# A change to a kernel

A Trainium2 kernel in raw Bass. Each change is traced through the code before it is run; then its result is given, and at the end why.

## The inputs

From the reference program:

~~~python
D_MODEL = 1024
BATCH = 1
SEQ = 512
DEPTH = 1
DEC_BATCH = 8
DEC_SEQ = 4
PAST_LEN = 4096
PAGE_SIZE = 128
S5_WIDTH = D_MODEL // 2
S5_GROUP = 16
S5_GROUPS = S5_WIDTH // S5_GROUP
S5_STATE = 64
CONV_WIDTH = D_MODEL // 2
CONV_K = 31
N_MEM = 256
XA_HEADS = 4
XA_HEAD_DIM = D_MODEL // 8
XA_WIDTH = XA_HEADS * XA_HEAD_DIM
N_BRANCH = 3
IN_WIDTH = S5_WIDTH + 2 * CONV_WIDTH + XA_WIDTH + N_BRANCH * D_MODEL
PEER_HEADS = 8
PEER_NKEYS = 128
PEER_N_EXPERTS = PEER_NKEYS * PEER_NKEYS
PEER_KEY_DIM = D_MODEL // 4
PEER_HALF = PEER_KEY_DIM // 2
PEER_TOPK = 16
PEER_BLOCK = 256
RMS_EPS = 1e-6
LN_EPS = 1e-5
kernel_name = 'hybrid_s5_conformer_memxattn_peer_step'
~~~

The reference program's inputs, by name, type and shape:

~~~text
x_prompt: float32 [1, 512, 1024]
x_sample: float32 [8, 4, 1024]
mem_prompt: float32 [1, 256, 1024]
state_ssm_re: float32 [1, 8, 32, 64]
state_ssm_im: float32 [1, 8, 32, 64]
state_conv: float32 [1, 8, 30, 512]
cache_mem_k: float32 [1, 8, 256, 4, 128]
cache_mem_v: float32 [1, 8, 256, 4, 128]
norm1_g: float32 [1, 1024]
w_in: float32 [1, 1024, 5120]
b_in: float32 [1, 5120]
s5_log_dt: float32 [1, 32]
s5_a_re: float32 [1, 32, 64]
s5_a_im: float32 [1, 32, 64]
s5_b_re: float32 [1, 32, 64, 16]
s5_b_im: float32 [1, 32, 64, 16]
s5_c_re: float32 [1, 32, 16, 64]
s5_c_im: float32 [1, 32, 16, 64]
s5_d: float32 [1, 32, 16]
s5_glu_w: float32 [1, 512, 512]
s5_glu_b: float32 [1, 512]
w_s5_proj: float32 [1, 512, 1024]
conv_dw_w: float32 [1, 31, 512]
conv_dw_b: float32 [1, 512]
conv_ln_g: float32 [1, 512]
conv_ln_b: float32 [1, 512]
w_conv_proj: float32 [1, 512, 1024]
mem_norm_g: float32 [1, 1024]
w_mem_k: float32 [1, 1024, 512]
w_mem_v: float32 [1, 1024, 512]
w_xa_proj: float32 [1, 512, 1024]
w_out: float32 [1, 1024, 1024]
norm2_g: float32 [1, 1024]
peer_w_q: float32 [1, 1024, 2048]
peer_sub_keys: float32 [1, 2, 128, 128]
peer_u: float32 [1, 16384, 1024]
peer_v: float32 [1, 16384, 1024]
final_norm_g: float32 [1024]
~~~

## The kernel

This version passes the check below. Parts that the changes do not touch are left out, as marked.

~~~python
from contextlib import ExitStack
import concourse.bass as bass
from concourse import mybir
F32 = mybir.dt.float32
I32 = mybir.dt.int32
U32 = mybir.dt.uint32
ALU = mybir.AluOpType
ACT = mybir.ActivationFunctionType
AX = mybir.AxisListType
P = 128
D = 1024
KD = D // P
HALF = 512 // P
# ... lines 14 to 28 left out
MEM = 256
# ... lines 30 to 104 left out
EXPERTS = ([(t, h) for t in range(3) for h in range(PH)] + [(4, 0), (4, 1)] + [(3, h) for h in range(PH)])
NJ = len(EXPERTS)
BLOCKS = [range(lo, hi) for lo, hi in ((0, 4), (4, 8), (8, 12), (12, 16), (16, 20), (20, 24), (24, 26), (26, 30),
                                       (30, NJ - 1), (NJ - 1, NJ))]
BLOCK_OF = {n: b for b, jobs in enumerate(BLOCKS) for n in jobs}
SPLIT = 10
def whole(n, j):
    return EXPERTS[n][0] == TILES or (n == NJ - 1 and j >= SPLIT)
def block_of(n, j):
    return BLOCK_OF[n] - int(n == NJ - 1 and j < SPLIT)
def vector_rows(n):
    return (15,) if n == NJ - 1 else ()
def groups_of(n):
    ends = (4, 8, 12, 16) if n < NJ - 1 else (4, 8, 10, 11, 12, 13, 14, 15, 16)
    return [range(lo, hi) for lo, hi in zip((0,) + ends, ends)]
GROUPS = [(n, r) for n in range(NJ) for r in groups_of(n)]
# ... lines 121 to 123 left out
for _n in range(NJ):
# ... lines 125 to 144 left out
def hybrid_step(nc, a, o):
    ctx = ExitStack()
    with ctx:
        def sem(name):
            return ctx.enter_context(nc.semaphore(name))
        R = 10496
# ... lines 151 to 191 left out
        memT = at(R + 24576, KD, MEM)
# ... lines 193 to 220 left out
        B8 = at(SM + 84, 2, G)
        A4 = at(SM + 148, G)
        B4 = at(SM + 180, G)
        dve_t = at(SM + 212, 2, 64)
        A64 = at(SM + 472, 2, G)
        B64 = at(SM + 536, 2, G)
        rcol = at(SM + 600, 2)
        mcol = at(SM + 634, 2)
        mx_b, nmx_b, asum_b, ars_b = (at(SM + 602 + 8 * i, 4, 2) for i in range(4))
        kT_b = at(22912, HEADS, MEM)
        vm_b = at(23936, 896), at(38144, P)
        def values_b(m, h):
            n = 512 * m + P * h
            return vm_b[0][:, n:n + P] if n < 896 else vm_b[1]
        def shares_b(b):
            return (qT, cact)[b][:, 0:2, 0:FIRST]
        h2sq = at(30976, KD, FIRST)
        xbT = at(44728, KD, FIRST)
        late_w = at(0, 4, 1024)
        kept_w = at(33024, 4, 1024)
        qbuf = at(4096, 2, 2, RQ)
        gsg_b = at(22912, 2, 3, REST)
        merged_b = at(44728, KD, REST)
        h2T_b = at(47032, KD, REST)
        h2sq_b = at(38328, KD, RQ)
        rcol_b = at(SM + 634, 3)
        xbT_b = at(6144, KD, RQ)
        ytile = at(6144, D)
        gf = at(23808, D)
        rings = at(12544, 4, 2 * D), at(24832, RING - 4, 2 * D)
        diag = at(37120, DIAGS, P)
        def row(g):
            i = g % RING
            return rings[0][:, i, :] if i < 4 else rings[1][:, i - 4, :]
        def xb(t):
            return at(10496 + 1024 * t if t < 2 else 38328 + 1024 * (t - 2), D)
        def h2(t):
            return at(42680 + 1024 * t if t < 2 else 20736 + 1024 * (t - 2), D)
        def sc(n):
            if n < 24:
                start = (6144 + 544 * n if n < 4 else 20736 + 544 * (n - 4) if n < 8 else 6144 + 544 * (n - 4) if n < 10
                         else 41592 + 544 * (n - 10) if n < 12 else 5632 + 256 * (n - 12) if n < 14
                         else 6144 + 544 * (n - 8) if n < 16 else 47032 + 256 * (n - 16))
            else:
                start = 9664 + 544 * (n - 24) if n < 26 else 44728 + 256 * (n - 26)
            return at(start, 2, P)
        S0 = 49440
        idx = at(S0, 8, TOPK).bitcast(U32)
        weight = at(S0 + 128, 8, TOPK)
        dots = at(S0 + 256, 2, TOPK)
        gel = at(S0 + 288, 2, TOPK)
        cv = at(S0 + 320, 4, TOPK)
        ce = at(S0 + 384, 4, TOPK)
        gate = ce
        esum = at(S0 + 448, 4)
        ers = at(S0 + 452, 4)
        tv = at(S0 + 456, 2, TOPK)
        tif = at(S0 + 488, 2, TOPK)
        tiu = at(S0 + 520, 2, TOPK).bitcast(U32)
        ciu = at(S0 + 552, TOPK).bitcast(U32)
        hlu = at(S0 + 568, 2, TOPK).bitcast(U32)
        hlf = at(S0 + 600, 2, TOPK)
        i12 = at(S0 + 632, 2, TOPK)
        top = at(S0 + 664, 1)
        cand = at(S0 + 672, 16, 16)
        eq = at(S0 + 928, 16, 16)
        Q0 = 50720
        fold = at(Q0 + 192, 32)
        fold64 = at(SM + 640, 64)
        fss, frs = at(Q0 + 226, 1), at(Q0 + 227, 1)
        fss_b = at(Q0 + 224, 1)
        iota16 = at(Q0 + 228, TOPK)
        def c(name, i=0, n=1):
            s = COLS[name][0] + i
            return const[:, s:s + n]
        consts_in, s5_in, x_in, mem_in, h0_in = (sem(n) for n in ("consts_in", "s5_in", "x_in", "mem_in", "h0_in"))
        w_in = [sem(f"w_in{i}") for i in range(WS)]
        full = [sem(f"full{i}") for i in range(4)]
        free = [sem(f"free{i}") for i in range(4)]
        made = sem("made")
# ... lines 301 to 306 stand in the diff
            "ain_history_in", "ain_ok", "conv_out", "mem_out", "state_out"))
        t_zero, t_in = sem("t_zero"), sem("t_in")
        us_zero, ubuf_ok, u_ok, scan_ok, ybuf_ok, y_in = (sem(n) for n in (
            "us_zero", "ubuf_ok", "u_in_chunks", "scan_ok", "ybuf_ok", "y_in"))
        max_ok, p_ok, exp_ok = (sem(n) for n in ("max_ok", "p_ok", "samples_exp_ok"))
        swapped_in, q_zero, q_masked, p_zero, p_masked, first_q_out = (sem(n) for n in (
            "swapped_states_in", "q_zero", "q_masked", "p_zero", "p_masked", "first_query_out"))
        p_half = sem("first_half_masked")
        chunks_ok = sem("chunks_added")
        half_routed = sem("half_routed")
        kv_copied, bmax_ok, bp_ok = sem("memory_copied"), sem("late_max_ok"), sem("late_shares_ok")
        cin = [sem(f"cache_in{i}") for i in range(3)]
        c_used = [sem(f"cache_used{i}") for i in range(3)]
        zz_ok, zg_ok, lnx_ok, lsq_ok, lr_ok, cact_ok = (sem(n) for n in (
            "zz_ok", "zg_ok", "lnx_ok", "lsq_ok", "lr_ok", "cact_ok"))
        merged_ok, x2_in, h2T_ok, h2sq_ok, square_sums, rcol_ok, xbT_ok, first_q, gf_in, iota_ok = (sem(n) for n in (
            "merged_ok", "x2_in", "h2T_ok", "h2sq_ok", "square_sums", "rcol_ok", "xbT_ok", "first_query", "gf_in", "iota_ok"))
        h2sq_added = sem("h2sq_added")
        routed, cdiff, cexp = (sem(n) for n in ("routed", "cdiff", "cexp"))
        row_in = [sem(f"row_in{i}") for i in range(RING)]
        u_used, gel_ok, w_ok, diag_ok, gate_ok = (sem(n) for n in ("u_used", "gel_ok", "w_ok", "diag_ok", "gate_ok"))
        v_used = [sem("v_used_by_pe"), sem("v_used_by_dve")]
        slot_free = sem("slot_free")
        acc_step, acc_ok, fsq_ok, fms_ok, frt_ok, yt_ok, yt_out = (sem(n) for n in (
            "acc_step", "acc_ok", "fsq_ok", "fms_ok", "frt_ok", "yt_ok", "yt_out"))
        bank_full = [sem(f"bank_full{i}") for i in range(4)]
        bank_free = [sem(f"bank_free{i}") for i in range(4)]
        late_in = [sem(f"late_w_in{i}") for i in range(4)]
        kept_in = [sem(f"kept_w_in{i}") for i in range(4)]
        x2b_in, mergeb_ok, h2sqb_ok, h2rb_ok, rcolb_ok, xbTb_ok = (sem(n) for n in (
            "x2b_in", "mergeb_ok", "h2sqb_ok", "h2rb_ok", "rcolb_ok", "xbTb_ok"))
        block = ctx.enter_context(nc.Block())
        def pair(name):
            return pairs[JOB[name][0]]
        def filled(eng, name):
            p, n = JOB[name]
            eng.wait_ge(full[p], n + 1)
            return pairs[p]
        def emptied(eng, name):
            p, n = JOB[name]
            eng.wait_ge(free[p], n + 1)
        def drained(name):
            return free[JOB[name][0]]
        def bank(name):
            i = BANK[name][0]
            return pairs[2 + i // 2][:, i % 2, :]
        def bank_filled(eng, name):
            i, n = BANK[name]
            eng.wait_ge(bank_full[i], n + 1)
            return bank(name)
        def bank_emptied(eng, name):
            i, n = BANK[name]
            eng.wait_ge(bank_free[i], n + 1)
        def bank_drained(name):
            return bank_free[BANK[name][0]]
        def flat(p, n=TOK):
            return p.rearrange("p a b -> p (a b)")[:, 0:n]
        def two(p):
            return p[:, :, 0:HT]
        def one_bank(p):
            return p[:, 0, 0:FIRST]
        def grouped(p, lo, hi):
            return [p[:, i // 7, 72 * (i % 7):72 * (i % 7) + 72] for i in range(hi - lo)]
        def halves(v):
            return v.rearrange("p (a b) -> p a b", a=2)
        def utq(j):
            v = ut[:, j, :]
            return (v[:, 0:SEQ].rearrange("p (j c) -> p j c", j=L),
                    v[:, SEQ:].rearrange("p (t b) -> p t b", t=NT))
# ... lines 376 to 382 stand in the diff
                    before = LOADED_BEFORE[name]
                    sp.wait_ge(full[before % 4], before // 4 + 1)
                sp.dma_start(wring[:, s, 0:k * P], src).then_inc(w_in[s], 16)
            def cache(lo, hi):
                for n in range(lo, hi):
                    if n >= 3:
                        sp.wait_ge(c_used[n % 3], n // 3)
                    src = a["cache_k"][n] if n < NB else a["cache_v"][n - NB]
                    sp.dma_start(cring[:, n % 3, :], src).then_inc(cin[n % 3], 16)
            def gates(lo, hi):
                for n in range(lo, hi):
                    load(GATES[n], a["w_in"][16 + 8 * (n % 3) + n // 3])
# ... lines 395 to 400 stand in the diff
                if j == 1:
                    sp.dma_start(s5p, a["s5_pack"]).then_inc(s5_in, 16)
            sp.dma_start(h0.rearrange("p a b c -> p (a b c)"), a["h0"]).then_inc(h0_in, 16)
            for j in range(4):
                load(f"u{j}", a["w_in"][j])
            for j in range(4):
                load(f"ag{j}", a["w_in"][8 + j])
                load(f"ai{j}", a["w_in"][4 + j])
            for j in range(4):
                load(f"q{j}", a["w_in"][12 + j])
            gates(0, 2)
            filled(sp, "T")
            cache(0, 3)
            gates(2, 7)
            cache(3, 11)
            gates(7, 22)
            cache(11, 16)
            gates(22, 24)
            for j in range(4):
                load(f"glu{j}", a["glu_w"][j], HALF)
            def products(lo, hi):
                for n in PRODUCTS[lo:hi]:
                    q, b = int(n[1]), int(n[3])
                    load(n, a["proj"][b][q], HALF)
            products(0, 5)
            filled(sp, "glu3")
            products(5, 8)
            sp.dma_start(h2T, a["x_t"][:, :, 0:FIRST]).then_inc(x2_in, 16)
            products(8, 12)
            sp.dma_start(kT_b, kT).then_inc(kv_copied, 16)
            products(12, 14)
            for m, v in enumerate(vm_b):
                sp.dma_start(v, vm.rearrange("p a b -> p (a b)")[:, 896 * m:896 + P * m]).then_inc(kv_copied, 16)
            products(14, 18)
            sp.dma_start(h2T_b, a["x_t"][:, :, FIRST:]).then_inc(x2b_in, 16)
            products(18, 3 * KD)
            for j in range(8):
                load(f"o{j}", a["w_out"][j])
            def late_load(name, src, k=KD):
                m = BANK_LOADS.index(name)
                if m < 4:
                    before = JOB_NUMBER[f"o{m + 2}"]
                    sp.wait_ge(full[before % 4], before // 4 + 1)
                elif m < 6:
                    sp.wait_ge(first_q, m - 1)
                else:
                    bank_filled(sp, BANK_LOADS[m - 4])
                sp.dma_start(late_w[:, m % 4, 0:k * P], src).then_inc(late_in[m % 4], 16)
            def kept_loads():
                sp.wait_ge(lnx_ok, 2 * HALF - 1)
                for i in range(4):
                    sp.dma_start(kept_w[:, i, :], a["peer_q"][2 + i]).then_inc(kept_in[i], 16)
            for h in range(PH):
                if h == 1:
                    kept_loads()
                for b in range(2):
                    if f"Aq{h}.{b}" not in KEPT:
                        late_load(f"Aq{h}.{b}", a["peer_q"][2 * h + b])
            for q in range(KD):
                for b in range(3):
                    late_load(f"g{q}.{b}", a["w_in"][16 + 8 * b + q])
                    late_load(f"p{q}.{b}", a["proj"][b][q], HALF)
            for j in range(KD):
                late_load(f"w{j}", a["w_out"][j])
            sp.wait_ge(mergeb_ok, 2 * KD)
            sp.dma_start(gf, a["final_g"].partition_broadcast(P)).then_inc(gf_in, 16)
            for h in range(PH):
                for b in range(2):
                    late_load(f"q{h}.{b}", a["peer_q"][2 * h + b])
            for n, t in enumerate((0, 1, 2, 4, 3)):
                sp.wait_ge(yt_ok, n + 1)
                rows = P if t < TILES else NB * NT
                if t == 3:
                    break
                sp.dma_start(o["y"][t * P:t * P + rows, :], ytile[0:rows, :]).then_inc(yt_out, 16)
            for half in range(2):
                sp.wait_ge(yt_ok, TILES + 1 + half)
                cols = slice(512 * half, 512 * half + 512)
                sp.dma_start(o["y"][3 * P:4 * P, cols], ytile[:, cols]).then_inc(yt_out, 16)
            sp.wait_ge(yt_out, 16 * (TILES + 2))
            sp.wait_ge(conv_out, 16 * (1 + HALF))
            sp.wait_ge(mem_out, 32)
            sp.wait_ge(state_out, 32)
        @block.gpsimd
        def _(pool):
# ... lines 486 to 540 left out
            for g in range(TOPK * NJ):
# ... lines 542 to 561 left out
        def _(pe):
# ... lines 563 to 595 left out
            def keys_of_memory(j):
                w = loaded(f"k{j}")
                ps = begin(f"k{j}")
                for k in range(KD):
                    if j == 0:
                        pe.wait_ge(m_ok, k + 1)
                    mm = pe.matmul(ps[:, 0, 0:MEM], w[:, k, :], memT[:, k, :], start=(k == 0), stop=(k == KD - 1))
# ... lines 603 to 617 left out
            for j in range(4):
# ... lines 619 to 622 left out
                for m in range(2):
                    for k in range(KD):
                        mm = pe.matmul(ps[:, m, (j - 1) * P:(j + 1) * P], memT[:, k, m * P:(m + 1) * P],
# ... lines 626 to 944 left out
                            mm = pe.matmul(ps[:, MEM * h:MEM * (h + 1)], qT[:, 2 * b + h, t * P:(t + 1) * P],
                                           kT_b[:, 2 * b + h, :], start=True, stop=True)
                            if h == 1:
                                mm.then_inc(bank_full[BANK[name][0]], 1)
                            yield
                            continue
                        for m in range(2):
                            part = share[:, h, P * m:P * (m + 1)]
                            if stage == "t":
                                n = 2 * h + m
                                mm = pe.transpose(ps[:, P * n:P * (n + 1)], part, ident)
                            else:
                                mm = pe.matmul(ps[:, P * h:P * (h + 1)], values_b(m, 2 * b + h), part,
                                               start=(m == 0), stop=(m == 1))
                            if h == 1 and m == 1:
                                mm.then_inc(bank_full[BANK[name][0]], 1)
                            yield
            def rest_of_trunk():
                for h in range(EARLY_HEADS, PH):
                    yield from first_heads(h, h + 1)
                    if h == 3:
                        yield from late_attention(2, "a")
                    if h == 4:
                        yield from late_attention(2, "t")
                    if h == 5:
                        yield from late_attention(2, "o")
                        yield from late_attention(3, "a")
                    if h == 6:
                        yield from late_attention(3, "t")
                for q in range(KD):
                    for b in range(3):
                        yield from dense(f"g{q}.{b}", nT[:, :, FIRST:], KD)
                        if (q, b) == (0, 2):
                            yield from late_attention(3, "o")
                            for k in range(2):
                                bank_emptied(pe, f"bo3.{k}")
                        yield from dense(f"p{q}.{b}", (zg, cact, qT)[b][:, :, FIRST:], HALF)
                for _ in range(8):
                    yield
                pe.wait_ge(mergeb_ok, 2 * KD)
                for j in range(KD):
                    yield from dense(f"w{j}", merged_b, KD)
                for _ in range(4):
                    yield
                for t in range(2, 5):
                    yield from turned(f"ht{t}.0", h2T_b, t, P if t < TILES else NB * NT, 4)
                for b in range(2):
                    yield from dense_query(0, b)
                yield from late_squares()
                for t in range(2, 5):
                    yield from turned(f"ht{t}.1", h2T_b, t, P if t < TILES else NB * NT, KD)
                for _ in range(4):
                    yield
                for t in range(2, 5):
                    for b in range(2):
                        yield from turned(f"xt{t}.{b}", xbT_b, t, P, KD)
                for h in range(PH):
                    for b in range(2):
                        if h + 1 < PH:
                            yield from dense_query(h + 1, b)
                    if h + 1 == PH:
                        for _ in range(15):
                            yield
                    for b in range(2):
                        ps = begin_bank(f"s{h}.{b}")
                        bank_emptied(pe, f"q{h}.{b}")
                        for t in range(3):
                            mm = pe.matmul(ps[:, t * P:(t + 1) * P], qbuf[:, h % 2, b, t * P:(t + 1) * P],
                                           keys[:, b, :], start=True, stop=True)
                            if t == 2:
                                mm.then_inc(bank_full[BANK[f"s{h}.{b}"][0]], 1)
                            yield
            def dense_query(h, b):
                yield from dense(f"q{h}.{b}", xbT_b[:, :, 0:REST], KD, None if h else xbTb_ok)
            late = rest_of_trunk()
            for p in range(2):
                emptied(pe, f"xt{p}")
            for n in range(NJ):
                rows = P if EXPERTS[n][0] < TILES else 32
                mine = [j for j in range(TOPK) if j not in vector_rows(n)]
# ... lines 1025 to 1031 stand in the diff
                    if j in mine:
                        g = TOPK * n + j
                        nth = V_USERS[g][1]
                        begun = g == 0 or block_of((g - 1) // TOPK, (g - 1) % TOPK) != b
                        ended = g == TOPK * NJ - 2 or block_of((g + 1) // TOPK, (g + 1) % TOPK) != b
                        if begun and b >= 2:
                            pe.wait_ge(acc_step, b - 1)
                        pe.wait_ge(diag_ok, nth)
                        d, v = diag[:, (nth - 1) % DIAGS, :], row(g)[:, D:]
                        for h in range(2):
                            if whole(n, j):
                                mm = pe.matmul(acc[0:rows, h, :], d[:, 0:rows], v[:, h * 512:(h + 1) * 512],
                                               start=begun, stop=ended)
                                continue
                            for r in range(2):
                                own, put = slice(64 * r, 64 * r + 64), slice(64 * ((r + h) % 2), 64 * ((r + h) % 2) + 64)
                                mm = pe.matmul(acc[put, r, :], d[own, 0:64], v[own, h * 512:(h + 1) * 512],
                                               start=begun, stop=ended)
                        mm.then_inc(v_used[0], 1)
                    for _ in range(late_matmuls(j)):
                        next(late, None)
        @block.scalar
# ... lines 1054 to 1059 stand in the diff
                act.activation(xsq[:, k, :], nT[:, k, :], ACT.Square).then_inc(xsq_ok, 1)
            def key_out(j):
                ps = filled(act, f"k{j}")
                act.activation(kT[:, j, :], ps[:, 0, 0:MEM], ACT.Copy).then_inc(drained(f"k{j}"), 1)
            for j in range(3):
                key_out(j)
            emptied(act, "ssx")
            act.activation(xr, xr, ACT.Sqrt).then_inc(rms_ok, 1)
            emptied(act, "ssm")
            act.activation(mr, mr, ACT.Sqrt)
            act.activation(mcol, mcol, ACT.Sqrt).then_inc(rms_ok, 1)
            act.wait_ge(s5_in, 16)
            act.activation(at(tab, G), s5p[:, 0:G], ACT.Tanh, scale=1.0 / 16).then_inc(s5_scan_in, 1)
            key_out(3)
            act.wait_ge(epad_ok, 1)
            act.activation(at(tab + 288 * 2, 288), at(tab + 288 * 2, 288), ACT.Tanh, scale=0.5).then_inc(s5_scan_in, 1)
            act.activation(at(tab + 288 * 3, 288), at(tab, 288), ACT.Sin)
            act.activation(at(tab + 288 * 4, 288), at(tab + 288, 288), ACT.Sin)
            act.activation(at(tab + 2304, G), at(tab + 2304, G), ACT.Sin, scale=0.5).then_inc(s5_scan_in, 1)
            act.wait_ge(consts_in, 16)
            ps = filled(act, "v")
            act.wait_ge(key_step, 1)
            act.activation(vm[:, 0, :], ps[:, 0, :], ACT.Copy, scale=mcol[:, 0:1])
            act.activation(vm[:, 1, :], ps[:, 1, :], ACT.Copy, scale=mcol[:, 1:2]).then_inc(drained("v"), 1)
            hist = ain[:, :, ARUN:].rearrange("p c (b k) -> p c b k", b=NB)
            def glu_input(j):
                ps = filled(act, f"ag{j}")
                if j >= 2:
                    act.wait_ge(ain_ok, j - 1)
                act.activation(halves(sg[:, j % 2, :]), two(ps), ACT.Sigmoid, bias=c("b_in", 8 + j)
                               ).then_inc(drained(f"ag{j}"), 1)
                ps = filled(act, f"ai{j}")
                act.activation(ain[:, j, PAD:PAD + HT], ps[:, 0, 0:HT], ACT.Identity, bias=c("b_in", 4 + j))
                act.activation(ain[:, j, PAD + HT:ARUN], ps[:, 1, 0:SEQ - HT], ACT.Identity, bias=c("b_in", 4 + j))
                act.activation(hist[:, j, :, PAD:], ps[:, 1, SEQ - HT:HT].rearrange("p (b t) -> p b t", b=NB),
                               ACT.Identity, bias=c("b_in", 4 + j)).then_inc(drained(f"ai{j}"), 1)
            def gates(lo, hi):
                for n in range(lo, hi):
                    ps = filled(act, GATES[n])
                    act.activation(gsg[:, n, :], one_bank(ps), ACT.Sigmoid, bias=c("b_in", 16 + 8 * (n % 3) + n // 3)
                                   ).then_inc(drained(GATES[n]), 1)
            for j in range(4):
                ps = filled(act, f"u{j}")
                dst = utq(j)
                act.activation(dst[0][:, :, 0:HT // L], ps[:, 0, 0:HT].rearrange("p (c j) -> p j c", j=L),
                               ACT.Identity, bias=c("b_in", j))
                act.activation(dst[0][:, :, HT // L:NC], ps[:, 1, 0:SEQ - HT].rearrange("p (c j) -> p j c", j=L),
                               ACT.Identity, bias=c("b_in", j))
                act.activation(dst[1], ps[:, 1, SEQ - HT:HT].rearrange("p (b t) -> p t b", b=NB),
                               ACT.Identity, bias=c("b_in", j)).then_inc(drained(f"u{j}"), 1)
            glu_input(0)
            glu_input(1)
            ps = filled(act, "TT")
            act.activation(turned_T, flat(ps, 1024), ACT.Copy).then_inc(drained("TT"), 1)
            def turned_functions(b):
                ps = flat(filled(act, f"ET{b}"), 1024).rearrange("p (g n) -> p g n", g=8)
                act.activation(ET[:, 8 * b:8 * b + 8, :], ps, ACT.Copy).then_inc(drained(f"ET{b}"), 1)
            turned_functions(0)
            ps = flat(filled(act, "T"), 1024).rearrange("p (g o) -> p o g", o=32)
            last = Tm[:, L - 1]
            act.activation(last, ps[:, 0:CG, :], ACT.Copy).then_inc(drained("T"), 1)
            act.wait_ge(t_zero, 1)
            emptied(act, "T")
            for i in range(L - 1):
                act.dma_start(Tm[0:CG * (i + 1), i], last[CG * (L - 1 - i):, :]).then_inc(t_in, 16)
            for b in range(1, 4):
                if b == 2:
                    act.wait_ge(ubuf_ok, 16)
                turned_functions(b)
            glu_input(2)
            for i, (lo, hi) in enumerate(PARTS):
                ps = filled(act, f"z0{i}")
                for k in range(0, hi - lo, 7):
                    n = min(7, hi - lo - k)
                    part = ps[:, k // 7, 0:72 * n].rearrange("p (g n) -> p g n", g=n)
                    act.activation(Z[:, 0, lo + k:lo + k + n, NB + 1:], part[:, :, 0:NC], ACT.Copy)
                    ins = act.activation(zs[:, lo + k:lo + k + n, :], part[:, :, NC:], ACT.Copy)
                ins.then_inc(drained(f"z0{i}"), 1)
            for i in range(3):
                emptied(act, f"z0{i}")
# ... lines 1140 to 1395 left out
            for g in range(TOPK * NJ):
                n, j = g // TOPK, g % TOPK
                k = GROUP_OF[n, j]
                if j == GROUPS[k][1][0]:
                    gelu_of(k)
                    if g == TOPK * NJ - 1:
# ... lines 1402 to 1412 left out
                if j == (2 if n else 7) and n + 1 < NJ:
# ... lines 1414 to 1428 left out
        def _(dve):
# ... lines 1430 to 1436 left out
            for k in range(KD):
                dve.wait_ge(msq_ok, k + 1)
                ts(memT[:, k, :], memT[:, k, :], c("gm", k), None, ALU.mult).then_inc(m_ok, 1)
# ... lines 1440 to 1908 left out
            def add_block(b):
                n = BLOCKS[b][-1]
                last = TOPK * n + TOPK - 1 + (SPLIT if n == NJ - 2 else 0)
# ... lines 1912 to 1936 left out
                        link(dve.reciprocal(ars_b[:, n, :], asum_b[:, n, :]))
                        share = shares_b(b)
                        tt(share, share, ars_b[:, n, :].unsqueeze(2).to_broadcast([P, 2, MEM]), ALU.mult
                           ).then_inc(bp_ok, 1)
                for q in range(KD):
                    dst = merged_b[:, q, :]
                    for b in range(3):
                        yield PLACE[f"p{q}.{b}"] + 6
                        bank_emptied(dve, f"g{q}.{b}")
                        ps = bank_filled(dve, f"p{q}.{b}")
                        g = gsg_b[:, q % 2, b, :]
                        tt(g if b else dst, g, ps[:, 0:REST], ALU.mult).then_inc(bank_drained(f"p{q}.{b}"), 1)
                        if b:
                            bank_emptied(dve, f"p{q}.{b}")
                            dve.wait_ge(mergeb_ok, 2 * q + b - 1)
                            bank_emptied(dve, f"p{q}.0")
                            tt(dst, dst, g, ALU.add).then_inc(mergeb_ok, 1)
                for j in range(KD):
                    yield PLACE[f"w{j}"] + 8
                    if j == 0:
                        dve.wait_ge(x2b_in, 16)
                    ps = bank_filled(dve, f"w{j}")
                    tt(h2T_b[:, j, :], ps[:, 0:REST], h2T_b[:, j, :], ALU.add).then_inc(bank_drained(f"w{j}"), 1)
                    bank_emptied(dve, f"w{j}")
                    ts(xbT_b[:, j, 0:REST], h2T_b[:, j, :], c("g2", j), None, ALU.mult)
                    ts(xbT_b[:, j, REST:].rearrange("p (r t) -> p r t", r=3),
                       h2T_b[:, j, FIRST:].unsqueeze(1).to_broadcast([P, 3, 32]), c("g2", j), None, ALU.mult
                       ).then_inc(xbTb_ok, 1)
                yield PLACE["sq"] + 8
                ps = bank_filled(dve, "sq")
                ts(rcol_b, ps[:, 0:12].rearrange("p (t c) -> p t c", t=3)[:, :, 0], 1.0 / D, RMS_EPS, ALU.mult, ALU.add
                   ).then_inc(bank_drained("sq"), 1)
                yield PLACE["sq"] + 10
                dve.wait_ge(h2rb_ok, 1)
                dve.reciprocal(rcol_b, rcol_b).then_inc(rcolb_ok, 1)
            late = rest_of_trunk()
            due = next(late)
            finished = 0
            def scores_in(n):
                t, h = EXPERTS[n]
                for b in range(2):
                    if t < 2:
                        bank_emptied(dve, f"As{h}.{b}")
                    elif t < TILES:
                        bank_emptied(dve, f"s{h}.{b}")
                    else:
                        for k in range(4):
                            bank_emptied(dve, f"s{4 * h + k}.{b}")
            route_first()
            dve.wait_ge(rcol_ok, 2)
            link(dve.reciprocal(rcol, rcol))
            dve.sem_inc(rcol_ok, 1)
            for t in range(2):
                emptied(dve, f"ht{t}")
                emptied(dve, f"xt{t}")
            def first_routes():
                for n in range(1, LAG + 1):
                    yield from route(n)
            def mean_of(t):
                rows = P if t < TILES else NB * NT
                dve.wait_ge(fsq_ok, finished + 1)
                ts(frs[0:rows, :], fss[0:rows, :], 1.0 / D, RMS_EPS, ALU.mult, ALU.add).then_inc(fms_ok, 1)
            def scaled(t):
                rows = P if t < TILES else NB * NT
                dve.wait_ge(frt_ok, finished + 1)
                link(dve.reciprocal(frs[0:rows, :], frs[0:rows, :]))
                stt(ytile[0:rows, :], h2(t)[0:rows, :], frs[0:rows, 0:1], gf[0:rows, :], ALU.mult, ALU.mult
                    ).then_inc(yt_ok, 1)
            for n in range(NJ):
                ways = first_routes() if n == 0 else route(n + LAG) if n + LAG < NJ else iter(())
                for j in range(TOPK):
                    dot(n, j)
                    k = 4 * n + j // GROUP
                    if j % GROUP == 0 and k and (n < NJ - 1 or j <= 8):
                        weigh(k - 1)
                    if n == NJ - 1 and j >= 8 and j == GROUPS[GROUP_OF[n, j]][1][-1]:
                        weigh(GROUP_OF[n, j])
                    if n == 0 and j == GROUP - 1:
                        gates(0)
                    for _ in range(2 if n else 5 if j >= GROUP else 0):
# ... lines 2017 to 2023 stand in the diff
                    if n in FINISH:
                        if j == 8:
                            if not finished:
                                dve.wait_ge(gf_in, 16)
                            dve.wait_ge(acc_step, BLOCK_OF[n - 1])
                            dve.sem_inc(acc_ok, 1)
                        if j == 12:
                            mean_of(FINISH[n])
                        if j == 15:
                            scaled(FINISH[n])
                            finished += 1
                for _ in ways:
                    pass
            last = TOPK * NJ - 1
            dve.wait_ge(v_used[0], V_USERS[last - 1][1])
            dve.wait_ge(w_ok, len(GROUPS))
            for half in range(2):
                cols = slice(512 * half, 512 * half + 512)
                stt(h2(3)[:, cols], row(last)[:, D + 512 * half:D + 512 * half + 512], weight[:, (NJ - 1) % 8, 15:16],
                    pairs[BLOCK_OF[NJ - 1] % 2][:, half, :], ALU.mult, ALU.add).then_inc(acc_ok, 1)
            dve.wait_ge(fsq_ok, finished + 2)
            ts(frs, fss, fss_b, D * RMS_EPS, ALU.add, ALU.add).then_inc(fms_ok, 1)
            dve.wait_ge(frt_ok, finished + 1)
            link(dve.reciprocal(frs, frs))
            for half in range(2):
                cols = slice(512 * half, 512 * half + 512)
                stt(ytile[:, cols], h2(3)[:, cols], frs, gf[:, cols], ALU.mult, ALU.mult).then_inc(yt_ok, 1)
OUTS = (("y", (TOK, D)), ("ssm_p", (P, G)), ("ssm_s", (P, G, NB)), ("conv_p", (P, HALF, PAD)),
        ("conv_s", (P, HALF, NB, PAD)), ("mem_k", (P, HEADS, MEM)), ("mem_v", (P, 2, 512)))
def kernel(x_prompt, x_sample, mem_prompt, state_ssm_re, state_ssm_im, state_conv,
           cache_mem_k, cache_mem_v, norm1_g, w_in, b_in, s5_log_dt, s5_a_re, s5_a_im,
           s5_b_re, s5_b_im, s5_c_re, s5_c_im, s5_d, s5_glu_w, s5_glu_b, w_s5_proj,
           conv_dw_w, conv_dw_b, conv_ln_g, conv_ln_b, w_conv_proj, mem_norm_g,
           w_mem_k, w_mem_v, w_xa_proj, w_out, norm2_g, peer_w_q, peer_sub_keys,
           peer_u, peer_v, final_norm_g):
    import numpy as np
    import concourse.bacc as bacc
    from concourse.bass_utils import run_bass_kernel_spmd
    def cols(v):
        return np.asarray(v).reshape(-1, P).T
    def blocks(w):
        w = np.asarray(w)
        k, m = w.shape
        return np.ascontiguousarray(w.reshape(k // P, P, m // P, P).transpose(2, 1, 0, 3)).reshape(m // P, P, k)
    def stack(re, im):
        re, im = np.asarray(re), np.asarray(im)
        return np.concatenate([np.moveaxis(re, 1, 0), np.moveaxis(im, 1, 0)], 0)
    x = np.concatenate([np.asarray(x_prompt)[0], np.asarray(x_sample).reshape(NB * NT, D)], 0)
    conv_w = np.asarray(conv_dw_w)[0].T.reshape(HALF, P, TAPS).transpose(1, 0, 2).reshape(P, HALF * TAPS)
    keys = np.asarray(peer_sub_keys)[0].transpose(2, 0, 1).reshape(P, 2 * P)
    d_rows = np.tile(np.asarray(s5_d)[0].T, (L, 1))
    consts = np.concatenate([cols(b_in[0]), cols(norm1_g[0]), cols(mem_norm_g[0]), cols(norm2_g[0]),
                             cols(s5_glu_b[0]), conv_w, cols(conv_dw_b[0]), cols(conv_ln_g[0]),
                             cols(conv_ln_b[0]), d_rows, keys], 1)
    br, bi, cr, ci = (np.asarray(v)[0] for v in (s5_b_re, s5_b_im, s5_c_re, s5_c_im))
    cr, ci = cr.transpose(0, 2, 1), ci.transpose(0, 2, 1)
    ar, ai = np.asarray(s5_a_re)[0], np.asarray(s5_a_im)[0]
    s5 = np.concatenate([np.tile(np.asarray(s5_log_dt), (P, 1)), stack(ar, ar), stack(ai, ai)]
                        + [stack(*v).reshape(P, G * CG) for v in ((br, bi), (bi, br), (cr, ci), (ci, cr))], 1)
    hr, hi = (np.asarray(v)[0].transpose(1, 2, 0) for v in (state_ssm_re, state_ssm_im))
    given = {
        "x_t": x.T.reshape(KD, P, TOK).transpose(1, 0, 2),
        "mem_t": np.asarray(mem_prompt)[0].T.reshape(KD, P, MEM).transpose(1, 0, 2),
        "consts": consts, "s5_pack": s5,
        "h0": np.stack([stack(hr, hi), stack(hi, hr)], 1).reshape(P, 2 * G * NB),
        "conv_hist": np.asarray(state_conv)[0].transpose(2, 0, 1).reshape(HALF, P, NB, PAD).transpose(1, 0, 2, 3),
        "cache_k": np.asarray(cache_mem_k)[0].transpose(0, 3, 2, 1).reshape(NB, P, HEADS * MEM),
        "cache_v": np.asarray(cache_mem_v)[0].reshape(NB, 2, P, 512).transpose(0, 2, 1, 3).reshape(NB, P, 1024),
        "w_in": blocks(w_in[0]), "w_mem_k": blocks(w_mem_k[0]), "w_mem_v": blocks(w_mem_v[0]),
        "glu_w": blocks(s5_glu_w[0]),
        "proj": np.stack([blocks(w[0]) for w in (w_s5_proj, w_conv_proj, w_xa_proj)]),
        "w_out": blocks(w_out[0]), "peer_q": blocks(peer_w_q[0]),
        "peer_uv": np.concatenate([np.asarray(peer_u)[0], np.asarray(peer_v)[0]], 1),
        "final_g": np.asarray(final_norm_g),
    }
    nc = bacc.Bacc("TRN2", target_bir_lowering=False, num_devices=1)
    given = {f"in_{k}": np.ascontiguousarray(v) for k, v in given.items()}
    a = {k[3:]: nc.dram_tensor(k, v.shape, mybir.dt.from_np(v.dtype), kind="ExternalInput").ap()
         for k, v in given.items()}
    o = {k: nc.dram_tensor(f"out_{k}", shape, F32, kind="ExternalOutput").ap() for k, shape in OUTS}
    hybrid_step(nc, a, o)
    got = run_bass_kernel_spmd(nc, [given], core_ids=[0]).results[0]
    y, sp, ss, cp, cs, mk, mv = (np.asarray(got[f"out_{k}"]) for k, _ in OUTS)
    def rows(v):
        return v[0:N], v[N:P]
    pr, pi = (v.T.reshape(1, 1, G, N) for v in rows(sp))
# ... lines 2110 to 2115 left out
~~~

## The check

Each version is built for the chip and then run in the instruction-level simulator with its race detector on. The run must end, and the outputs must be finite and agree with the reference within bounds. A version can fail by a data race, a semaphore race, a deadlock, NaN or inf, wrong values, a read of memory that it has not written, or a refusal by the build. The simulator fills memory that was never written with NaN and refuses most reads of bytes that still belong to an earlier tile.

## Change 1, to the kernel above

~~~diff
--- before.py
+++ after.py
@@ -301,6 +301,7 @@
         pool_step, dve_step, conv_step, scan_step, route_step = (sem(n) for n in (
             "pool_step", "dve_step", "conv_step", "scan_step", "route_step"))
         msq_ok, xsq_ok, rms_ok, m_ok, n_ok = (sem(n) for n in ("msq_ok", "xsq_ok", "rms_ok", "m_ok", "n_ok"))
+        mem2_in = sem("second_half_of_memory_in")
         sums_ok, key_step = sem("squares_added"), sem("memory_keys_scaled")
         epad_ok, s5_scan_in = sem("epad_ok"), sem("s5_functions_ok")
         ain_zero, ain_ok, conv_out, mem_out, state_out = (sem(n) for n in (
@@ -376,7 +377,7 @@
         @block.sync
         def _(sp):
             sp.dma_start(const, a["consts"]).then_inc(consts_in, 16)
-            sp.dma_start(memT, a["mem_t"]).then_inc(mem_in, 16)
+            sp.dma_start(memT[:, 0:HALF, :], a["mem_t"][:, 0:HALF, :]).then_inc(mem_in, 16)
             def load(name, src, k=KD):
                 s, n = LOAD[name]
                 if n:
@@ -395,6 +396,8 @@
             for j in range(4):
                 load(f"k{j}", a["w_mem_k"][j])
                 if j == 0:
+                    sp.dma_start(memT[:, HALF:, :], a["mem_t"][:, HALF:, :]).then_inc(mem2_in, 16)
+                if j == 1:
                     sp.dma_start(nT, a["x_t"]).then_inc(x_in, 16)
             for j in range(4):
                 load(f"v{j}", a["w_mem_v"][j])
@@ -1025,7 +1028,7 @@
                 for j in range(TOPK):
                     b = block_of(n, j)
                     acc = pairs[b % 2]
-                    if n == NJ - 1 and j == 13:
+                    if n == NJ - 1 and j == 12:
                         pe.wait_ge(acc_step, b)
                         for h in range(2):
                             pe.matmul(acc[:, h, :], ident, h2(3)[:, h * 512:(h + 1) * 512], start=False, stop=False)
@@ -1054,6 +1057,8 @@
         def _(act):
             act.wait_ge(mem_in, 16)
             for k in range(KD):
+                if k == HALF:
+                    act.wait_ge(mem2_in, 16)
                 act.activation(msq[:, k, :], memT[:, k, :], ACT.Square).then_inc(msq_ok, 1)
             act.wait_ge(x_in, 16)
             for k in range(KD):
@@ -2017,7 +2022,7 @@
                         next(ways, None)
                     while due is not None and due <= TOPK * n + j:
                         due = next(late, None)
-                    if j == (12 if n == NJ - 1 else 10) and n and n == BLOCKS[BLOCK_OF[n]][0]:
+                    if j == (11 if n == NJ - 1 else 10) and n and n == BLOCKS[BLOCK_OF[n]][0]:
                         add_block(BLOCK_OF[n] - 1)
                     if j == 12 and n + 1 < NJ:
                         gates(n + 1)
~~~

### Trace

1. Hunks in order:
   - A semaphore `mem2_in` is added.
   - The DMA into `memT` now carries k slices 0:4 on `mem_in`.
   - Slices 4:8 are issued after `load("k0")` on `mem2_in`, and the `nT` load moves from after k0 to after k1.
   - PE's `ident` matmul of `h2(3)` moves from j=13 to j=12 of job 33.
   - ACT waits on `mem2_in` at k=4.
   - DVE's `add_block(8)` moves from j=12 to j=11 of job 33.

2. Does one more semaphore overrun the 256 that the Trainium skill's overview gives? The named ones come to about 120. RING is bounded by `rings` ending at `diag`: 24832 + 2048*(RING-4) <= 37120 gives at most 10. WS is left out but counts weight slots of 1024 words. The total stays far below 256.

3. Are both halves legal and complete? HALF = 512//128 = 4 and KD = 8, so 0:4 and 4: cover `memT` [128, 8, 256] exactly once. Each side is [128, 4, 256], F32, with partitions in dim 0 and a contiguous last run. The destinations are disjoint.

4. Who reads slices 4..7 before they land? ACT passes `mem_in` >= 16 and squares k=0..3. At k=4 it waits `mem2_in` >= 16, the full increment of the only DMA on that semaphore, which the Trainium skill's DMA page gives as the sign that all data landed. DVE waits `msq_ok` >= k+1 before scaling `memT[:, k, :]`; at k=4 that value is 5, incremented only after ACT's wait. PE waits `m_ok` >= k+1 in k0. At k=7 all eight counts are required, so the later key and value matmuls sit behind them on PE. DVE writing slices 0..3 while the second DMA lands touches other bytes.

5. Can SP stall before the second half goes out? Only `load("k0")` precedes it, the first use of its slot, and `if n:` skips the wait. `nT` now follows `load("k1")`. Even a slot wait there would ask for a completed k0, whose memory inputs are already issued. ACT waits `x_in` only after the memory squares, and `nT` arrives with the same semaphore and count, so a later arrival only delays.

6. Tail numbers: EXPERTS has 24 + 2 + 8 = 34 jobs, so n=33 is last. `block_of(33, j)` is 8 for j<10 and 9 from j=10. Block 8 sits in pairs[0], block 9 in pairs[1]. At j=10 `begun` is true and PE waits `acc_step` >= 8. At j=12 it now waits `acc_step` >= 9.

7. Does add_block(8) supply the 9? `begun` for block b needs b-1 adds before it reuses the pair of block b-2, so add_block(b) brings the count to b+1, here 9. That body is partly left out; its call count is unchanged.

8. Is block 8 finished for DVE at j=11? `last` = 16*32+15+10 = 537, which is job 33, j=9. That is PE's final block 8 matmul and does not depend on the new j=12 wait. Its diagonal needs group 8..9; DVE calls `weigh` for that group at j=9, then for groups 10 and 11 at their own j, before the add. Even if ACT ran one gelu ahead of its diagonals, dots 10 and 11 are issued by then. PE can go through j=9, 10 and 11 without the add.

9. Could the earlier PE wait close a cycle? PE at j=12 waits for DVE j=11. DVE at j=11 needs dot 11, gelu of 11 and PE j=9. Row slots for those come from earlier jobs' matmuls, diagonal slots from earlier matmuls, all before PE j=12. The ACT body that fills `diag` is left out; the printed order gives no need for PE 12 before DVE 11.

10. Is `ident` at j=12 correct in PSUM? Matmuls 10 and 11 are whole, 128 rows by 512 columns for each h, and j=10 has start=True. By the Trainium skill's PSUM page the bits are then set over both banks, so start=False adds. `ended` holds only at g=542, j=14. DVE reads pairs[0] while PE fills pairs[1], different banks.

11. Is `h2(3)` stable while PE reads it? Its last earlier write is add_block(8), behind `acc_step` 9. The final `stt` into `h2(3)` waits `v_used[0]` for j=14, a later matmul on PE, whose matmuls complete in program order. A finish step at j=12 for job 33 would still follow the add on DVE.

12. The riskiest access is PE's read of `h2(3)` one step earlier, closed by `pe.wait_ge(acc_step, b)` together with the matching DVE move. The split memory load is closed by the wait at `k == HALF`. The forecast is a pass, with residual doubt in the omitted `add_block` and ACT bodies.

Verdict before the run: it passes the check (chance of passing: 90 in 100).

### Result

The version passed the check. It also gave the right result on a Trainium2 chip.

## Why change 1 passed

A near version failed with a semaphore race:

~~~text
SemaphoreRace: Activation (I-8410) waits for semaphore $103 mem_in >= 16, which can be met by SP (I-53) (incremented it to 16) and also by SP (I-55) (incremented it to 32): on hardware the wait may pass after either.
~~~

From that version to this one:

~~~diff
--- before.py
+++ after.py
@@ -302,4 +302,5 @@
             "pool_step", "dve_step", "conv_step", "scan_step", "route_step"))
         msq_ok, xsq_ok, rms_ok, m_ok, n_ok = (sem(n) for n in ("msq_ok", "xsq_ok", "rms_ok", "m_ok", "n_ok"))
+        mem2_in = sem("second_half_of_memory_in")
         sums_ok, key_step = sem("squares_added"), sem("memory_keys_scaled")
         epad_ok, s5_scan_in = sem("epad_ok"), sem("s5_functions_ok")
@@ -396,5 +397,5 @@
                 load(f"k{j}", a["w_mem_k"][j])
                 if j == 0:
-                    sp.dma_start(memT[:, HALF:, :], a["mem_t"][:, HALF:, :]).then_inc(mem_in, 16)
+                    sp.dma_start(memT[:, HALF:, :], a["mem_t"][:, HALF:, :]).then_inc(mem2_in, 16)
                 if j == 1:
                     sp.dma_start(nT, a["x_t"]).then_inc(x_in, 16)
@@ -1058,5 +1059,5 @@
             for k in range(KD):
                 if k == HALF:
-                    act.wait_ge(mem_in, 32)
+                    act.wait_ge(mem2_in, 16)
                 act.activation(msq[:, k, :], memT[:, k, :], ACT.Square).then_inc(msq_ok, 1)
             act.wait_ge(x_in, 16)
~~~

The easiest place to break is the split load of `memT`. Both halves are in flight together: SP issues slices 0:4, then the k0 weights, then slices 4:8, and nothing waits between the two.

In the near version both DMAs incremented `mem_in`, and ACT waited `mem_in` for 16 and later for 32. Its message says the wait for `mem_in >= 16` can be met by I-53 (to 16) and also by I-55 (to 32). These are the first and second half: SP's printed code has no other increment of `mem_in`, and the differing lines put the second one there. The Trainium skill's DMA page gives the chip's side: a DMA raises its semaphore by pieces, and two in flight on one semaphore can fill each other's count. ACT could then square slices not yet landed.

Here the second half has its own semaphore, `.then_inc(mem2_in, 16)`, and ACT has `act.wait_ge(mem2_in, 16)` at `k == HALF`. Each wait has one DMA that can meet it. DVE scales slice k behind `msq_ok`, and PE's k0 reads behind `m_ok`, so both inherit that order.

The tail move holds as well. PE at j=12 waits `acc_step` for 9, and DVE now issues `add_block(8)` at j=11. Block 8's last matmul is g=537, job 33, j=9, which is ahead of that wait on PE. The body of `add_block` is partly left out.

The trace in hindsight. The forecast was right. Step 4 decided it: it noted that `mem2_in` has only one DMA and that the full 16 means landed data, then followed the order through `msq_ok` and `m_ok`. It did not spell out that a shared `mem_in` would itself be a race. One clause of step 9 is false: it takes the row slots for dots up to j=11 from earlier jobs' matmuls. By step 2 RING is at most 10, so the slot of g=539 (job 33, j=11) was last used at g=529 (job 33, j=1) or later, in the same job. That use is still ahead of PE's j=12, so the conclusion of the step stands. Recounted: 34 jobs, `last` = 512 + 15 + 10 = 537 (job 33, j=9), `ended` for block 9 at g=542 (j=14), PE's waits at 8 and 9. Steps 7, 8, 9 and 11 leaned on left-out parts of `add_block`, of ACT's loop, of `weigh` and of FINISH; the pass settles those doubts for this program in the simulator, and the chip run gave the right result.

To carry over. When one DMA is split into two that are in flight together and the consumer waits for the first part alone, check that each part has its own semaphore and that the consumer waits on the second one before its first read of the second part.
